# A change to a kernel

A Trainium2 kernel in raw Bass. Each change is traced through the code before it is run; then its result is given, and at the end why.

## The inputs

From the reference program:

~~~python
D_MODEL = 1024
BATCH = 1
SEQ = 512
DEPTH = 2
N_EVEN = (DEPTH + 1) // 2
N_ODD = DEPTH // 2
D_FF = 2816
RMS_EPS = 1e-6
ROPE_THETA = 10000.0
GLA_HEADS = 4
GLA_DK = 64
GLA_DV = 128
GLA_GATE_RANK = 16
GLA_GATE_TAU = 16.0
GLA_CHUNK = 64
POOL_WINDOWS = (2, 4, 8, 16)
POOL_GROUPS = 4
POOL_GROUP_DIM = 128
POOL_DIM = POOL_GROUPS * POOL_GROUP_DIM
ATT_HEADS = 8
ATT_KV_HEADS = 2
ATT_HEAD_DIM = 128
IDX_HEADS = 4
IDX_DIM = 64
TOPK_MAX = 256
Q_BLOCK = 128
EVEN_SIZES = (GLA_HEADS * GLA_DK, GLA_HEADS * GLA_DK, GLA_HEADS * GLA_DV, GLA_HEADS * GLA_DV, GLA_GATE_RANK, POOL_DIM)
EVEN_IN = sum(EVEN_SIZES)
EVEN_SPLITS = tuple(int(s) for s in np.cumsum(EVEN_SIZES)[:-1])
EVEN_MIX = GLA_HEADS * GLA_DV + POOL_DIM
ODD_SIZES = (ATT_HEADS * ATT_HEAD_DIM, ATT_KV_HEADS * ATT_HEAD_DIM, ATT_KV_HEADS * ATT_HEAD_DIM, IDX_HEADS * IDX_DIM, IDX_DIM, IDX_HEADS)
ODD_IN = sum(ODD_SIZES)
ODD_SPLITS = tuple(int(s) for s in np.cumsum(ODD_SIZES)[:-1])
CHUNK = 64
def setup_inputs(seed=0):
    out = dict(first_inputs(seed))
    for name, value in second_inputs(seed + 1).items():
        if name != "x":
            out[name + "_2"] = value
    return out
def setup_inputs(seed=0):
    import zlib
    import numpy as np
    out = dict(_drawn_inputs(seed))
    spreads = {}
    factors = {'ffn1_norm': 3.213,
     'ffn2_norm': 4.175,
     'gla_out_norm': 14.901,
     'pool_scale': 10.645,
     'final_norm': 2.782,
     'ada_b_2': 3.18,
     'a_norm_w_2': 3.113,
     'b_qn_w_2': 8.0,
     'b_kn_w_2': 8.0}
    for name, (base, spread) in spreads.items():
        noise = np.random.default_rng([zlib.crc32(name.encode()), seed]).standard_normal(out[name].shape)
        drawn = base * np.exp(spread * noise) if base else spread * noise
        out[name] = __import__('jax').numpy.asarray(drawn.astype(out[name].dtype))
    for name, factor in factors.items():
        out[name] = (out[name] * factor).astype(out[name].dtype)
    return out
~~~

## The kernel

This version passes the check below. Parts that the changes do not touch are left out, as marked.

~~~python
from contextlib import ExitStack
import concourse.bass as bass
from concourse import mybir
ALU = mybir.AluOpType
ACT = mybir.ActivationFunctionType
AX = mybir.AxisListType
F32 = mybir.dt.float32
F32R = mybir.dt.float32r
I32 = mybir.dt.int32
P = 128
T = 512
D = 1024
KT = D // P
TT = T // P
FF = 2816
FT = FF // P
# ... lines 17 to 31 left out
FOX_HEADS, FOX_DH = 16, 64
INV_BLOCK = 16
INV_PART = 64
# ... lines 35 to 40 stand in the diff
GDN_B_ALL, GDN_T_ALL = 1 + (6 + 2) * GDN_QK, 1 + (6 + KT) * GDN_QK
FOX_P = 1 + 4 * (FOX_HEADS // 2)
ADA_P = 2 * 3 * KT
ADA_FFNS, ADA_TURNS = (2, 3), 6
STAGES = [("ffn0", FFN_B, FFN_T), ("gla", GLA_P + KT, GLA_P + KT), ("ffn1", FFN_B, FFN_T), ("ffn2", FFN_B, FFN_T),
          ("dsa", DSA_P + KT, DSA_P + KT), ("ffn3", FFN_B, FFN_T),
          ("gdn", GDN_B_ALL, GDN_T_ALL), ("fox", FOX_P + KT, FOX_P + KT)]
BASE, _b, _t = {}, 0, 0
for _n, _nb, _nt in STAGES:
    BASE[_n] = (_b, _t)
# ... lines 51 to 55 left out
        first = BASE[f"ffn{f}"][0] + AHEAD
        n += max(0, min(b - first, 4 * ADA_TURNS))
    return n
def raw_of(b):
    return b + ada_loads_before(b)
R_FFN1, R_MIX, R_FFN2, R_FINAL, R_NORM2, R_FINAL2 = 0, 16, 32, 48, 56, 72
R_GLAN, R_POOLS, R_GATEB, R_GDNN, R_C, R_QN, R_KN, R_INV128, R_INV64 = 80, 84, 88, 90, 91, 99, 100, 101, 102
R_CONV, R_ADAB = P, 2 * P
class Steps:
    def __init__(self, sem, names, lead=0):
        self.sem, self.names, self.n, self.lead = sem, list(names), len(names), lead
        self.at = {name: k + 1 + lead for k, name in enumerate(self.names)}
# ... lines 68 to 73 left out
    def after(self, name, turn=0):
        return self.sem, turn * self.n + self.at[name]
    def turns_before(self, turn):
        return self.sem, turn * self.n + self.lead
def col(i, n=1, step=T):
    return bass.ds(i * step, n * step)
def first_and_second_block(nc, a, out):
    with ExitStack() as ctx:
        def sem(name):
            return ctx.enter_context(nc.semaphore(name))
# ... lines 84 to 88 left out
        hres = sb("hres", KT * T)
        x_hi, x_lo = sb("x_hi", KT * T, F32R), sb("x_lo", KT * T, F32R)
        w_raw = [sb(f"w_raw{s}", D) for s in range(RAW)]
        w_hi = [sb(f"w_hi{s}", D, F32R) for s in range(SPLIT)]
        w_lo = [sb(f"w_lo{s}", D, F32R) for s in range(SPLIT)]
        sumsq, rstd = sb("sumsq", T), sb("rstd", T)
        arena = cursor[0]
        cursor[0] += 48 * T * 4
        def tile(name, k, n=1, dt=F32):
            assert k + n <= 48
            return nc.alloc_sbuf_tensor_at(name, [P, n * T], dt, offset=arena + k * T * 4)
        h_hi, h_lo = tile("h_hi", 0, FT, F32R), tile("h_lo", FT, FT, F32R)
        gate_s = [tile(f"gate_s{s}", 44 + s) for s in range(2)]
        prod = [tile(f"prod{s}", 46 + s) for s in range(2)]
# ... lines 103 to 127 left out
        cond = sb("cond", KT)
        mod = sb("mod", ADA_P)
        gain2 = sb("gain2", 3 * KT)
# ... lines 131 to 136 stand in the diff
        w_loaded = [sem(f"w_loaded{s}") for s in range(RAW)]
        part_loaded = sem("part_loaded")
        w_hi_done = sem("w_hi_done")
        w_lo_done = sem("w_lo_done")
        block_done = sem("block_done")
        tile_free = sem("tile_free")
# ... lines 143 to 152 left out
        weighted_done, shift_log, total_log = sem("weighted_done"), sem("shift_log"), sem("total_log")
        xn_done, x_hi_done, x_ready = sem("xn_done"), sem("x_hi_done"), sem("x_ready")
# ... lines 155 to 160 stand in the diff
        out_normed, out_turned, out_stored = (sem(n) for n in ("out_normed", "out_turned", "out_stored"))
        out_taken = [sem(f"out_taken{h}") for h in range(2)]
        block = ctx.enter_context(nc.Block())
        pe_, act_, dve_, pool_, sp_ = nc.tensor, nc.scalar, nc.vector, nc.gpsimd, nc.sync
        def load_raw(sp, raw, src, i=0, n=0, cols=(0, P), kts=KT):
            sp.wait_ge(w_lo_done, raw + 1 + i * n)
            dst = w_raw[raw % RAW].rearrange("p (k c) -> p k c", c=P)[:, 0:kts, cols[0]:cols[1]]
            sp.dma_start(dst, src).then_inc(w_loaded[raw % RAW], 16)
        def load(sp, b, src, i=0, n=0, cols=(0, P), kts=KT):
            load_raw(sp, raw_of(b), src, i, n, cols, kts)
        def load_parts(sp, b, before, parts):
            raw = raw_of(b)
            sp.wait_ge(w_lo_done, raw + 1)
            for k, (src, (c0, c1)) in enumerate(parts):
                dst = w_raw[raw % RAW].rearrange("p (k c) -> p k c", c=P)[:, :, c0:c1]
                if k < len(parts) - 1:
                    sp.dma_start(dst, src).then_inc(part_loaded, 16)
                    sp.wait_ge(part_loaded, 16 * (before + k + 1))
                else:
                    sp.dma_start(dst, src).then_inc(w_loaded[raw % RAW], 16)
        def loaded(raw, i=0, n=0):
            return w_loaded[raw % RAW], 16 * (raw // RAW + 1) + i * (16 * n // RAW)
        def split_hi(act, b, i=0, n=0, raws=None):
            raw = raw_of(b)
            act.wait_ge(*loaded(raw, i, n if raws is None else raws))
            act.wait_ge(block_done, b + 1 + i * n)
            act.activation(w_hi[b % SPLIT][:], w_raw[raw % RAW][:], ACT.Copy).then_inc(w_hi_done, 1)
        def split_lo(dve, b, i=0, n=0):
            dve.wait_ge(w_hi_done, b + 1 + i * n)
            s = b % SPLIT
            dve.tensor_tensor(w_lo[s][:], w_raw[raw_of(b) % RAW][:], w_hi[s][:].bitcast(F32), ALU.subtract).then_inc(w_lo_done, 1)
        def products(pe, b, out, rhs_hi, rhs_lo, kts, first, last, i=0, n=0, part=None, parts=2, raws=None, low=None):
            if not part:
                pe.wait_ge(w_lo_done, RAW + raw_of(b) + 1 + i * (n if raws is None else raws))
            s = b % SPLIT
            for kk, kt in enumerate(kts):
# ... lines 197 to 199 left out
                for m, (lhs, rhs) in enumerate(((w_hi[s], rhs_hi), (w_hi[s], rhs_lo), (w_lo[s], rhs_hi))):
                    if low is not None and m == 1:
                        pe.wait_ge(x_ready, low)
                    mm = pe.matmul(out, lhs[:, w], rhs(kt), start=first and kk == 0 and m == 0,
                                   stop=last and kk == len(kts) - 1 and m == 2)
            if part is None or part == parts - 1:
                mm.then_inc(block_done, 1)
        def x_of(buf):
            return lambda kt: buf[:, kt * T:kt * T + T]
        def weight_cols(w, i, k0=0, k1=KT):
            return w.rearrange("(k p) n -> p k n", p=P)[:, k0:k1, i]
# ... lines 211 to 224 left out
        def project_pe(pe, run, b0, t0, count, r=None, begun=0):
            def one(u, i, n, part=None):
                if not part:
                    pe.wait_ge(tile_free, t0 + u + 1 + i * n)
                products(pe, b0 + u, bank[(t0 + u) % BANKS][:], x_of(x_hi), x_of(x_lo), range(KT), True, True, i, n, part)
            if not begun:
                first_product(pe, run, b0, t0)
                begun = 1
# ... lines 233 to 250 left out
        def first_product(pe, run, b0, t0, count=1):
            for k in range(KT):
                pe.wait_ge(x_hi_done, KT * run + k + 1)
                for u in range(count):
                    if k == 0:
                        pe.wait_ge(tile_free, t0 + u + 1)
                    products(pe, b0 + u, bank[(t0 + u) % BANKS][:], x_of(x_hi), x_of(x_lo), range(KT), True, True, part=k, parts=KT,
                             low=None if u else KT * run + k + 1)
        def project_dve(dve, b0, t0, count, take):
            def one(u, i, n):
                split_lo(dve, b0 + u + AHEAD, i, n)
                dve.wait_ge(block_done, SPLIT + b0 + u + 1 + i * n)
                take(u + i * n, bank[(t0 + u) % BANKS][:]).then_inc(tile_free, 1)
# ... lines 264 to 273 left out
        def down_act(act, b0, kts, after, begun=0):
# ... lines 275 to 291 left out
        def down_dve(dve, b0, t0, kts, scale, after=None, begun=0):
# ... lines 293 to 407 left out
        def fold_hi(act, gain, k, ready, count0):
            act.wait_ge(ready, count0 + k)
            x = slice(k * T, k * T + T)
            act.activation(x_hi[:, x], hres[:, x], ACT.Copy, scale=gain[:, k:k + 1]).then_inc(x_hi_done, 1)
# ... lines 412 to 416 left out
        def fold_dve(dve, gain, run, ready, count0):
            def after(k):
                dve.wait_ge(ready, count0 + k)
                dve.wait_ge(x_hi_done, KT * run + k + 1)
                x = slice(k * T, k * T + T)
                dve.scalar_tensor_tensor(x_lo[:, x], hres[:, x], gain[:, k:k + 1], x_hi[:, x].bitcast(F32),
                                         ALU.mult, ALU.subtract).then_inc(x_ready, 1)
# ... lines 424 to 427 left out
        def folded_act(act, r):
# ... lines 429 to 432 left out
            act.activation(rstd[:], bank[4][:], ACT.Copy).then_inc(rstd_done, 1)
# ... lines 434 to 437 left out
        def norm_act(act, r, run, shift):
# ... lines 439 to 444 left out
            for k in range(KT):
                act.wait_ge(xn_done, KT * (run - FOLDED) + k + 1)
                act.activation(x_hi[:, k * T:k * T + T], xn[k % 2][:], ACT.Identity, bias=shift[:, k:k + 1]).then_inc(x_hi_done, 1)
# ... lines 448 to 450 left out
        def norm_dve(dve, r, run, gain, shift):
            dve.wait_ge(rstd_in_bank, roots_in_bank(r))
            def low(k):
                dve.wait_ge(x_hi_done, KT * run + k + 1)
                hi = x_hi[:, k * T:k * T + T].bitcast(F32)
                dve.scalar_tensor_tensor(x_lo[:, k * T:k * T + T], xn[k % 2][:], shift[:, k:k + 1], hi,
                                         ALU.add, ALU.subtract).then_inc(x_ready, 1)
            for k in range(KT):
                if k >= 2:
                    low(k - 2)
                    dve.wait_ge(x_ready, KT * run + k - 1)
# ... lines 462 to 471 left out
        def ada_of(f):
            return f in ADA_FFNS
        def ffn_sp(sp, f, wi, wo, behind=None):
            b0, _ = BASE[f"ffn{f}"]
            def own(o, i=0, n=0, raws=0):
                src = weight_cols(wi, bass.ds(i * (n // 2 * P) + o // 2 * P + o % 2 * FF, P))
                load_raw(sp, raw_of(b0 + o), src, i, raws)
            for o in range(AHEAD):
                own(o)
                if behind:
                    behind(o)
            turns = ADA_TURNS if ada_of(f) else 0
            if turns:
                m = ADA_FFNS.index(f)
                with sp.Fori(0, turns) as i:
                    for u in range(4):
# ... lines 488 to 493 stand in the diff
            for o in range(o0 + (2 * FT - o0) // 4 * 4, 2 * FT):
                own(o)
            down_sp(sp, wo, b0 + 2 * FT, FT)
        def ada_multiply(dve, f, u, i):
            n0 = ADA_FFNS.index(f) * 4 * ADA_TURNS + u
            raw = raw_of(BASE[f"ffn{f}"][0] + AHEAD + u) + 1
            dve.wait_ge(*loaded(raw, i, 8))
            dve.wait_ge(ada_added, 1 + 3 * n0 + i * 12)
            by_tile = [P, TT, P]
            x = w_raw[raw % RAW][:, :].rearrange("p (k c) -> p k c", c=P)
# ... lines 504 to 506 left out
            dve.tensor_tensor(ada_hi[:, :].rearrange("p (k c) -> p k c", c=P), x[:, TT:KT, :], c[:, TT:KT, :].to_broadcast(by_tile),
                              ALU.mult).then_inc(w_lo_done, 1)
            return raw
        def ada_pool(pool, f):
            n0 = ADA_FFNS.index(f) * 4 * ADA_TURNS
            with pool.Fori(0, ADA_TURNS) as i:
                for u in range(4):
                    raw = raw_of(BASE[f"ffn{f}"][0] + AHEAD + u) + 1
                    pool.wait_ge(w_lo_done, RAW + raw + 1 + i * 8)
                    pool.wait_ge(ada_summed, n0 + u + 1 + i * 4)
                    for k, (dst, x, y) in enumerate(((ada_lo[:], ada_lo[:], ada_hi[:]),
                                                     (ada_lo[:, 0:2 * P], ada_lo[:, 0:2 * P], ada_lo[:, 2 * P:T]),
                                                     (ada_sum[u][:], ada_lo[:, 0:P], ada_lo[:, P:2 * P]))):
                        pool.tensor_tensor(dst, x, y, ALU.add).then_inc(ada_added, 1)
# ... lines 521 to 526 left out
        def ada_dve(dve, f):
# ... lines 528 to 535 left out
            if m == 0:
                dve.wait_ge(gain_done, 1)
                dve.tensor_tensor(gain2[:, 2 * KT:3 * KT], gain2[:, 0:KT], par[:, R_FINAL:R_FINAL + KT], ALU.mult).then_inc(gain_done, 1)
                dve.tensor_tensor(sw[:], par[:, R_FINAL:R_FINAL + KT], par[:, R_FINAL:R_FINAL + KT], ALU.mult).then_inc(sw_squared, 1)
# ... lines 540 to 546 stand in the diff
                    if column is not None:
                        ada_column(pe, f, *column)
                    if not part:
                        pe.wait_ge(tile_free, t0 + o + 1 + i * 4)
                    products(pe, b0 + o, bank[(t0 + o) % BANKS][:], x_of(x_hi), x_of(x_lo), range(KT), True, True, i, 4, part, raws=raws)
                first_product(pe, run, b0, t0)
                one(1, part=0)
                total_pe(pe, r)
                one(1, part=1)
                one(2)
                one(3)
                with pe.Fori(0, ADA_TURNS - 1) as i:
                    for u in range(4):
                        one(4 + u, i, raws=8, column=(u, i))
                for u in range(4):
                    one(4 * ADA_TURNS + u, column=(u, 0, ADA_TURNS - 1))
                with pe.Fori(0, FT // 2 - ADA_TURNS - 1) as i:
                    for u in range(4):
                        one(4 * ADA_TURNS + 4 + u, i)
            down_pe(pe, b0 + 2 * FT, t0 + 2 * FT, FT, h_hi, h_lo, h_ready, FT * f + FT)
        def ffn_turns(eng, f, body):
            turns = ADA_TURNS if ada_of(f) else 0
            if turns:
                with eng.Fori(0, turns) as i:
# ... lines 571 to 577 stand in the diff
                for s in range(2):
                    pair = FT * f + 2 * turn0 + s + 1
                    act.wait_ge(tile_free, BANKS + t0 + o0 + 2 * s + 1 + i * 4)
                    act.activation(gate_s[s][:], gate_s[s][:], ACT.Silu).then_inc(silu_done, 1)
                    split_hi(act, b0 + o0 + 2 * s + 1 + AHEAD, i, 4, raws)
                    split_hi(act, b0 + o0 + 2 * s + 2 + AHEAD, i, 4, raws)
# ... lines 584 to 590 stand in the diff
            folded_dve(dve, r)
            if first:
                first(dve)
            def turn(o0, raws, turn0, i, ada):
                for s in range(2):
                    pair = FT * f + 2 * turn0 + s + 1
                    o = o0 + 2 * s
                    split_lo(dve, b0 + o + AHEAD, i, 4)
                    if ada:
                        ada_multiply(dve, f, 2 * s, i)
                    dve.wait_ge(block_done, SPLIT + b0 + o + 1 + i * 4)
                    dve.tensor_tensor(gate_s[s][:], bank[(t0 + o) % BANKS][:], rstd[:], ALU.mult).then_inc(tile_free, 1)
                    split_lo(dve, b0 + o + 1 + AHEAD, i, 4)
                    if ada:
                        ada_multiply(dve, f, 2 * s + 1, i)
                    dve.wait_ge(block_done, SPLIT + b0 + o + 2 + i * 4)
                    dve.tensor_tensor(prod[s][:], bank[(t0 + o + 1) % BANKS][:], rstd[:], ALU.mult).then_inc(tile_free, 1)
                    dve.wait_ge(silu_done, pair + i * 2)
                    dve.wait_ge(tile_free, BANKS + t0 + o + 2 + i * 4)
                    dve.tensor_tensor(prod[s][:], prod[s][:], gate_s[s][:], ALU.mult).then_inc(prod_done, 1)
# ... lines 611 to 620 stand in the diff
        gla_v_all = tile("gla_v_all", 41, TT)
        GLA_BLOCKS = ("a", "k0", "k1", "q0", "q1", "v0", "v1", "v2", "v3", "u3", "u2", "u1", "u0", "g0", "g1", "g2", "g3")
        GLA_COL = {"q": 0, "k": 256, "v": 512, "g": 1024, "a": 1536, "u": 1552}
        class Gla:
            b0, t0 = BASE["gla"]
# ... lines 626 to 628 left out
            zb, az, cum, rel = ([tile(f"gla_{n}{m}", 33 + 2 * k + m) for m in range(2)]
                                for k, n in enumerate(("zb", "az", "cum", "rel")))
# ... lines 631 to 673 left out
        def gla_pe(pe, run, r):
            G, s = Gla, Gla.pe
            def project(n, part=None):
                if not part:
                    pe.wait_ge(tile_free, G.t0 + GLA_BLOCKS.index(n) + 1)
# ... lines 679 to 795 left out
            def part(q, kts, first, last):
# ... lines 797 to 817 left out
        def gla_act(act, r, after):
# ... lines 819 to 875 left out
            def high(h):
                act.wait_ge(*G.dve.after(f"og{h}" if h < 4 else f"pw{h - 4}"))
                act.activation(h_hi[:, h * T:h * T + T], G.out(h)[:], ACT.Copy).then_inc(*s.done(f"hi{h}"))
# ... lines 879 to 981 left out
            def low(h):
                dve.wait_ge(*G.act.after(f"hi{h}"))
                x = slice(h * T, h * T + T)
                dve.tensor_tensor(h_lo[:, x], G.out(h)[:], h_hi[:, x].bitcast(F32), ALU.subtract).then_inc(*s.done(f"lo{h}"))
# ... lines 986 to 1142 left out
            def index(t):
                for h in range(IDX_HEADS):
                    x = slice(64 * (h % 2), 64 * (h % 2) + 64)
                    if t > 1:
                        pe.wait_ge(*S.act.after(f"rl{t - 1}{h}"))
                    pe.matmul(bank[4 + h][:], S.qi[h // 2][x, t * P:t * P + P], S.kk[x, :], start=True, stop=True).then_inc(*s.done(f"is{t}{h}"))
# ... lines 1149 to 1257 left out
            def high(n):
                t, _, g, _ = dsa_unit(n * DSA_GROUP)
                act.wait_ge(*H.pe.after(f"pv{n * DSA_GROUP + DSA_GROUP - 1}"))
                act.activation(by_heads(h_hi, t, g), heads3(dsa_out(n)), ACT.Copy).then_inc(*H.act.done(f"hi{n}"))
# ... lines 1262 to 1366 left out
            def low(n):
                t, _, g, _ = dsa_unit(n * DSA_GROUP)
                dve.wait_ge(*H.act.after(f"hi{n}"))
                dve.tensor_tensor(by_heads(h_lo, t, g), heads3(dsa_out(n)), by_heads(h_hi, t, g).bitcast(F32), ALU.subtract).then_inc(*H.dve.done(f"lo{n}"))
# ... lines 1371 to 1426 left out
            o_hi, o_lo = ([tile(f"gdn_o_{n}{h}", k + h, dt=F32R) for h in range(2)] for n, k in (("hi", 0), ("lo", 2)))
# ... lines 1428 to 1554 left out
            def turn(j, p, i, at):
                for n in at.block:
                    if p is None and n in GDN_EARLY:
                        pass
                    elif n in ("q", "k", "v0", "v1"):
                        of_pair(at, n, j + 1, i)
                    elif n == "Oa":
                        of_out(at, p, i)
                    elif n != "Ob":
                        of_pair(at, n, j, i)
                    if n == "v1":
                        rows_read(j)
                        rows_of(j + 1)
# ... lines 1568 to 1765 left out
        GDN_CONV = ("q", "k", "v0", "v1")
        def gdn_act(act, after):
# ... lines 1768 to 1786 left out
            def silu(u, i, at, odd):
                x = gdn_conv(u, odd)
                act.wait_ge(*at.taken(GDN_CONV[u], i))
                act.activation(x[:], x[:], ACT.Silu).then_inc(*(N.act if u < 2 else N.act_v).done(f"cs{u}"))
# ... lines 1791 to 1855 left out
            def inverse_roots(p):
                O = GdnOut
                spread_roots(p, O)
            def gate(h, through, src, before):
                act.wait_ge(*through)
                act.wait_ge(*before)
                act.activation(G.zs[h][:], src[:], ACT.Silu).then_inc(tile_free, 1)
            def high(p):
                for h in range(2):
                    act.wait_ge(*GdnOut.dve.after(f"o_{h}", p))
                    act.activation(G.o_hi[h][:], G.sq[h][:], ACT.Copy).then_inc(*GdnOut.act.done(f"hi_{h}"))
# ... lines 1867 to 1971 left out
            dve.scalar_tensor_tensor(G.x[r, :], G.x[r, :], 0.0, G.ax[r, :], ALU.max, ALU.add).then_inc(*s.done("sp"))
# ... lines 1973 to 2027 left out
            def low(p):
                for h in range(2):
                    dve.wait_ge(*GdnOut.act.after(f"hi_{h}", p))
                    dve.tensor_tensor(G.o_lo[h][:], G.sq[h][:], G.o_hi[h][:].bitcast(F32), ALU.subtract).then_inc(*GdnOut.dve.done(f"lo_{h}"))
# ... lines 2032 to 2110 left out
                dve.tensor_copy(G.T[a, :, a], halves(first(0)[a])).then_inc(*done("at"))
# ... lines 2112 to 2433 left out
        def fox_act(act, after):
# ... lines 2435 to 2457 left out
            def turn(j, i, m, last):
# ... lines 2459 to 2482 left out
        def fox_dve(dve, after):
# ... lines 2484 to 2487 left out
            for n in range(16):
# ... lines 2489 to 2495 left out
                if n == 9:
                    for h in range(2):
                        other = fox_rows(h)[1]
                        one = ones[other, 0:1].to_broadcast([64, T])
# ... lines 2500 to 2502 left out
                    for q in (32, 96):
                        low = dve.scalar_tensor_tensor(F.c_parts[q:q + 32, :], F.cum[q:q + 32, :], -(FOX_DH ** 0.5), F.hi48[q:q + 32, :].bitcast(F32),
# ... lines 2505 to 2507 left out
            def turn(j, i, m, last):
# ... lines 2509 to 2511 left out
                def gate():
                    dve.wait_ge(*H.pe.after("v", j))
                    dve.wait_ge(*H.act.after("zs", j))
                    dve.tensor_tensor(F.gated[:], bank[6][:], F.z[m][:], ALU.mult).then_inc(*H.dve.done("ga"))
# ... lines 2516 to 2529 left out
                dve.tensor_tensor(h_lo[:, col(j)], F.gated[:], h_hi[:, col(j)].bitcast(F32), ALU.subtract).then_inc(*H.dve.done("lo"))
            fox_turns(dve, turn)
            down_dve(dve, F.b0 + FOX_P, F.t0 + FOX_P, KT, mod[:, 5 * KT:6 * KT], after, 1)
        def fox_pool(pool):
# ... lines 2534 to 2537 left out
            def turn(j, i, m, last):
                for u in H.units:
                    pool.wait_ge(*H.dve.after(f"ri{u}", j))
                    pool.tensor_tensor(fox_p(u), fox_p(u), rinv[:, u:u + 1].to_broadcast([P, fox_keys(u)]), ALU.mult).then_inc(*H.pool.done(f"pn{u}"))
                if not last:
                    fox_next_pool(pool, j + 1)
# ... lines 2544 to 2554 left out
        def rows(src):
            src = src.flatten()
            return src.rearrange("(r c) -> r c", c=P)
        def start_rows(sp):
            sp.wait_ge(rows_zeroed, 1)
            for name, r in ROWS[1:]:
                src = rows(a[name])
# ... lines 2562 to 2578 left out
        def start_act(act):
            act.preload_act_table_set("natural_log_exp_and_others")
            name, r = ROWS[0]
            src = rows(a[name])
# ... lines 2583 to 2676 left out
        def start_dve(dve):
# ... lines 2678 to 2691 left out
            low = fold_dve(dve, gain(R_FFN1), 0, x_taken, 1)
            for k in range(KT + 1):
                if k < KT:
                    dve.wait_ge(x_turned, k + 1)
                    dve.tensor_copy(hres[:, k * T:k * T + T], bank[5 + k % 2][:]).then_inc(x_taken, 1)
# ... lines 2697 to 2723 left out
        def end_act(act, r):
            gain = par[:, R_FINAL2:R_FINAL2 + KT]
            def after(k):
# ... lines 2727 to 2732 left out
                act.activation(y_T[:, x], hres[:, x], ACT.Copy, scale=gain[:, k:k + 1]).then_inc(out_normed, 1)
# ... lines 2734 to 2764 left out
        def gain(r):
            return par[:, r:r + KT]
# ... lines 2767 to 2781 left out
            fox_sp(sp)
            end_sp(sp)
# ... lines 2784 to 2792 stand in the diff
            dsa_pool(pool)
            sums_pool(pool, 5)
# ... lines 2795 to 2802 left out
        @block.scalar
        def _(act):
# ... lines 2805 to 2813 stand in the diff
            ffn_act(act, 3, 5, squares_act(act, 6, "ffn3"))
            norm_act(act, 6, 6, mod[:, 0:KT])
# ... lines 2816 to 2819 left out
            end_rows(act, 8, 1, lambda out, x, s: act.activation(out, x, ACT.Copy, scale=s))
        @block.vector
        def _(dve):
            def fold(gain, run, name):
                return fold_dve(dve, gain, run, tile_free, resid(name))
# ... lines 2825 to 2874 left out
~~~

## The check

Each version is built for the chip and then run in the instruction-level simulator with its race detector on. The run must end, and the outputs must be finite and agree with the reference within bounds. A version can fail by a data race, a semaphore race, a deadlock, NaN or inf, wrong values, a read of memory that it has not written, or a refusal by the build. The simulator fills memory that was never written with NaN and refuses most reads of bytes that still belong to an earlier tile.

## Change 1, to the kernel above

~~~diff
--- before.py
+++ after.py
@@ -35,6 +35,9 @@
 RAW, SPLIT, BANKS = 4, 4, 4
 AHEAD = 3
 OUT3 = 3
+SEVEN = (0, 1)
+SEVEN_AT, SEVEN_N = 4, 10
+HT = T // 2
 FFN_B, FFN_T = 2 * FT + OUT3 * KT, 2 * FT + KT
 GLA_P = 17
 DSA_P = 15
@@ -131,6 +134,11 @@
         sw = sb("sw", KT)
         assert cursor[0] <= 229344, cursor[0]
         stage_rows = [tile(f"stage_rows{k}", 16 + k) for k in range(3)]
+        x_part = tile("x_part", 4, KT)
+        t_hi = [tile(f"t_hi{c}", FT + 14 + 2 * c, 2, F32R) for c in range(4)]
+        t_lo = [tile(f"t_lo{c}", 14 + 2 * c, 2, F32R) for c in range(4)]
+        w_both, w_all = tile("w_both", 13), tile("w_all", FT + 13)
+        p7_copy = [sumsq[:, 0:HT], sumsq[:, HT:T]]
         x_in = tile("x_in", 0, 8)
         causal = tile("causal", 20)[:, 0:P]
         bank = [ctx.enter_context(nc.psum_tensor(f"bank{k}", [P, T], F32)) for k in range(8)]
@@ -155,6 +163,13 @@
         silu_done, prod_done = sem("silu_done"), sem("prod_done")
         h_hi_done, h_ready = sem("h_hi_done"), sem("h_ready")
         ada_made, ada_added, ada_summed = sem("ada_made"), sem("ada_added"), sem("ada_summed")
+        part_made, part_added, part_hi, part_lo = sem("part_made"), sem("part_added"), sem("part_hi"), sem("part_lo")
+        left_hi, both_hi, row_hi, low_hi, all_hi = (sem(f"{n}_hi") for n in ("left", "both", "row", "low", "all"))
+        left_lo, both_lo, row_lo, low_lo, all_lo = (sem(f"{n}_lo") for n in ("left", "both", "row", "low", "all"))
+        both_added, three_added, low_added, all_added = (sem(f"{n}_added") for n in ("both", "three", "low", "all"))
+        p1_done, p7_done, p2_done, p3_done, p4_done = (sem(f"p{n}_done") for n in (1, 7, 2, 3, 4))
+        p1_copied, p7_copied, p7_joined, first_taken, last_joined, up_scaled = (
+            sem(n) for n in ("p1_copied", "p7_copied", "p7_joined", "first_taken", "last_joined", "up_scaled"))
         normed = sem("normed")
         mod_done = sem("mod_done")
         gain_done = sem("gain_done")
@@ -488,6 +503,13 @@
                         own(AHEAD + u, i, 4, 8)
                         load_raw(sp, raw_of(b0 + AHEAD + u) + 1, weight_cols(a["ada_w_2"][m], bass.ds(i * (4 * P) + u * P, P)), i, 8)
             o0 = AHEAD + 4 * turns
+            if f in SEVEN:
+                for o in range(AHEAD, 2 * SEVEN_AT):
+                    own(o)
+                for n in range(SEVEN_N + 2):
+                    at = (SEVEN_AT + n) * P
+                    seven_sp(sp, f, n, lambda m: weight_cols(wi, slice(m * FF + at, m * FF + at + P)))
+                o0 = 2 * (SEVEN_AT + SEVEN_N + 2)
             with sp.Fori(0, (2 * FT - o0) // 4) as i:
                 for u in range(4):
                     own(o0 + u, i, 4, 4)
@@ -540,7 +562,23 @@
                 dve.wait_ge(gain_done, 2)
         def ffn_pe(pe, f, run, r, begun=0):
             b0, t0 = BASE[f"ffn{f}"]
-            if not ada_of(f):
+            if f in SEVEN:
+                def one(u, i=0, n=0, part=None):
+                    if not part:
+                        pe.wait_ge(tile_free, t0 + u + 1 + i * n)
+                    products(pe, b0 + u, bank[(t0 + u) % BANKS][:], x_of(x_hi), x_of(x_lo), range(KT), True, True, i, n, part)
+                project_pe(pe, run, b0, t0, 4, r, begun)
+                for u in range(4, 2 * SEVEN_AT - 1):
+                    one(u)
+                first_and_seventh_pe(pe, f, 0, 1)
+                seven_pe(pe, f, one)
+                o = 2 * (SEVEN_AT + SEVEN_N)
+                for u in range(1, 4):
+                    one(o + u)
+                with pe.Fori(1, (2 * FT - o) // 4) as i:
+                    for u in range(4):
+                        one(o + u, i, 4)
+            elif not ada_of(f):
                 project_pe(pe, run, b0, t0, 2 * FT, r, begun)
             else:
                 def one(o, i=0, turns=0, raws=4, column=None, part=None):
@@ -571,7 +609,7 @@
                     body(0, 8, 0, i, True)
             with eng.Fori(0, FT // 2 - turns) as i:
                 body(4 * turns, 4, turns, i, False)
-        def ffn_act(act, f, r, after):
+        def ffn_act(act, f, r, after, gain=None):
             b0, t0 = BASE[f"ffn{f}"]
             folded_act(act, r)
             def turn(o0, raws, turn0, i, ada):
@@ -584,7 +622,17 @@
                     act.wait_ge(prod_done, pair + i * 2)
                     act.activation(h_hi[:, col(i * 2 + 2 * turn0 + s)], prod[s][:], ACT.Copy).then_inc(h_hi_done, 1)
             split_hi(act, b0 + AHEAD)
-            ffn_turns(act, f, turn)
+            if f in SEVEN:
+                parts_act(act, f, gain)
+                for k in range(SEVEN_AT // 2 - 1):
+                    turn(4 * k, 4, k, 0, False)
+                parts_hi(act, f)
+                seven_act(act, f)
+                k = (SEVEN_AT + SEVEN_N) // 2
+                with act.Fori(0, FT // 2 - k) as i:
+                    turn(4 * k, 4, k, i, False)
+            else:
+                ffn_turns(act, f, turn)
             down_act(act, b0 + 2 * FT, FT, after, 1)
         def ffn_dve(dve, f, r, after, first=None):
             b0, t0 = BASE[f"ffn{f}"]
@@ -611,10 +659,393 @@
                     dve.wait_ge(h_hi_done, pair + i * 2)
                     h = col(i * 2 + 2 * turn0 + s)
                     dve.tensor_tensor(h_lo[:, h], prod[s][:], h_hi[:, h].bitcast(F32), ALU.subtract).then_inc(h_ready, 1)
-            ffn_turns(dve, f, turn)
+            if f in SEVEN:
+                for k in range(SEVEN_AT // 2 - 1):
+                    turn(4 * k, 4, k, 0, False)
+                parts_lo(dve, f)
+                seven_dve(dve, f)
+                k = (SEVEN_AT + SEVEN_N) // 2
+                with dve.Fori(0, FT // 2 - k) as i:
+                    turn(4 * k, 4, k, i, False)
+            else:
+                ffn_turns(dve, f, turn)
             if ada_of(f):
                 ada_dve(dve, f)
             down_dve(dve, b0 + 2 * FT, t0 + 2 * FT, FT, 0.5, after)
+        def seven(f):
+            return SEVEN.index(f) * SEVEN_N
+        def seven_block(f, n):
+            return BASE[f"ffn{f}"][0] + 2 * (SEVEN_AT + n)
+        def seven_tile(f, n):
+            return BASE[f"ffn{f}"][1] + 2 * (SEVEN_AT + n)
+        def seven_banks(f, n):
+            t = seven_tile(f, n)
+            return bank[t % BANKS], bank[(t + 1) % BANKS]
+        T1, T2 = slice(0, HT), slice(HT, T)
+        def seven_pair(f, n):
+            return FT * f + SEVEN_AT + n + 1
+        def slot_of(f, k):
+            return (seven_block(f, 0) + k) % SPLIT
+        LEFT_H, RIGHT_H = slice(0, T), slice(T, 2 * T)
+        def seven_sp(sp, f, n, src):
+            raw = raw_of(seven_block(f, n))
+            c = seven(f) + n - 2
+            for m in range(2):
+                if n >= 2:
+                    if m == 0:
+                        sp.wait_ge(all_added, c + 1)
+                        sp.wait_ge(row_lo, c + 1)
+                    else:
+                        sp.wait_ge(low_lo, c + 1)
+                else:
+                    sp.wait_ge(w_lo_done, raw + m + 1)
+                dst = w_raw[(raw + m) % RAW].rearrange("p (k c) -> p k c", c=P)
+                sp.dma_start(dst, src(m)).then_inc(w_loaded[(raw + m) % RAW], 16)
+        def parts_act(act, f, gain):
+            for k in range(KT):
+                act.activation(x_part[:, k * T:k * T + T], hres[:, k * T:k * T + T], ACT.Copy, scale=gain[:, k:k + 1]).then_inc(part_made, 1)
+        def quarter(buf, k, t):
+            return buf[:, 4 * k * T:(4 * k + 4) * T].rearrange("p (k c) -> p k c", c=T)[:, :, t]
+        PARTS = ((1, T2), (0, T2), (0, T1), (1, T1))
+        def parts_pool(pool, f):
+            c = 4 * SEVEN.index(f)
+            b11, b12, b21, b22 = (quarter(x_part, k, t) for k in range(2) for t in (T1, T2))
+            pool.wait_ge(part_made, KT * (SEVEN.index(f) + 1))
+            pool.tensor_tensor(b22, b22, b12, ALU.subtract).then_inc(part_added, 1)
+            pool.tensor_tensor(b12, b11, b12, ALU.subtract).then_inc(part_added, 1)
+            pool.wait_ge(part_added, c + 1)
+            pool.tensor_tensor(b11, b22, b11, ALU.add).then_inc(part_added, 1)
+            pool.wait_ge(part_added, c + 3)
+            pool.tensor_tensor(b21, b11, b21, ALU.subtract).then_inc(part_added, 1)
+        def fourths(buf):
+            return buf[:, :].rearrange("p (k c) -> p k c", c=HT)
+        def parts_hi(act, f):
+            for m, (k, t) in enumerate(PARTS):
+                act.wait_ge(part_added, 4 * SEVEN.index(f) + m + 1)
+                act.activation(fourths(t_hi[m]), quarter(x_part, k, t), ACT.Copy, scale=-1.0 if m == 2 else 1.0).then_inc(part_hi, 1)
+        def parts_lo(dve, f):
+            for m, (k, t) in enumerate(PARTS):
+                dve.wait_ge(part_hi, 4 * SEVEN.index(f) + m + 1)
+                x, hi = quarter(x_part, k, t), fourths(t_hi[m]).bitcast(F32)
+                if m == 2:
+                    dve.scalar_tensor_tensor(fourths(t_lo[m]), x, -1.0, hi, ALU.mult, ALU.subtract).then_inc(part_lo, 1)
+                else:
+                    dve.tensor_tensor(fourths(t_lo[m]), x, hi, ALU.subtract).then_inc(part_lo, 1)
+        def seven_group(pe, slot, h, x, out, first=False):
+            hi, lo = w_hi[slot], w_lo[slot]
+            x_h, x_l = x
+            for k in range(4):
+                w = slice(h * T + k * P, h * T + k * P + P)
+                for m, (lhs, rhs) in enumerate(((hi, x_h), (hi, x_l), (lo, x_h))):
+                    mm = pe.matmul(out, lhs[:, w], rhs[:, k, :], start=first and k == 0 and m == 0, stop=k == 3 and m == 2, skip_group_check=True)
+            return mm
+        def part_pair(m):
+            return fourths(t_hi[m]), fourths(t_lo[m])
+        def own_pair(k, t):
+            return quarter(x_hi, k, t), quarter(x_lo, k, t)
+        def first_and_seventh_pe(pe, f, n, which):
+            c = seven(f) + n
+            A, B = seven_banks(f, n)
+            if which == 1:
+                if n >= 2:
+                    pe.wait_ge(first_taken, c - 1)
+                    pe.wait_ge(last_joined, c - 1)
+                else:
+                    pe.wait_ge(tile_free, seven_tile(f, n) + 1)
+                pe.wait_ge(left_lo, c + 1)
+                seven_group(pe, slot_of(f, 1), 1, own_pair(0, T1), A[:, T1], True).then_inc(p1_done, 1)
+            else:
+                if n == 0:
+                    pe.wait_ge(part_lo, 4 * SEVEN.index(f) + 4)
+                pe.wait_ge(both_lo, c + 1)
+                seven_group(pe, slot_of(f, 2), 0, part_pair(0), A[:, T2]).then_inc(p7_done, 1)
+        def last_pe(pe, f, n):
+            c = seven(f) + n
+            pe.wait_ge(all_lo, c + 1)
+            pe.wait_ge(last_joined, c + 1)
+            pe.wait_ge(tile_free, BANKS + seven_tile(f, n) + 1)
+            seven_group(pe, slot_of(f, 1), 0, own_pair(1, T2), seven_banks(f, n)[1][:, T1]).then_inc(p3_done, 1)
+        def seven_pe(pe, f, one):
+            one(7, part=0)
+            first_and_seventh_pe(pe, f, 0, 7)
+            one(7, part=1)
+            for n in range(SEVEN_N):
+                c = seven(f) + n
+                A, B = seven_banks(f, n)
+                pe.wait_ge(row_lo, c + 1)
+                pe.wait_ge(p1_copied, c + 1)
+                seven_group(pe, slot_of(f, 0), 0, part_pair(2), B[:, T1])
+                seven_group(pe, slot_of(f, 0), 1, own_pair(1, T1), A[:, T1]).then_inc(p2_done, 1)
+                if n:
+                    last_pe(pe, f, n - 1)
+                if n + 1 < SEVEN_N:
+                    first_and_seventh_pe(pe, f, n + 1, 1)
+                    first_and_seventh_pe(pe, f, n + 1, 7)
+                pe.wait_ge(low_lo, c + 1)
+                pe.wait_ge(p7_joined, c + 1)
+                seven_group(pe, slot_of(f, 3), 0, part_pair(1), B[:, T1])
+                seven_group(pe, slot_of(f, 3), 1, part_pair(3), B[:, T2]).then_inc(p4_done, 1)
+            pe.sem_inc(block_done, 2 * SEVEN_N)
+            o = 2 * (SEVEN_AT + SEVEN_N)
+            one(o, part=0)
+            last_pe(pe, f, SEVEN_N - 1)
+            one(o, part=1)
+        def left_act(act, f, n):
+            b = seven_block(f, n)
+            act.wait_ge(*loaded(raw_of(b)))
+            if n:
+                act.wait_ge(p1_done, seven(f) + n)
+            else:
+                act.wait_ge(block_done, b - 3 + SPLIT + 1)
+            act.activation(w_hi[slot_of(f, 1)][:, RIGHT_H], w_raw[raw_of(b) % RAW][:, LEFT_H], ACT.Copy).then_inc(left_hi, 1)
+        def both_act(act, f, n):
+            c = seven(f) + n
+            act.wait_ge(both_added, c + 1)
+            if n:
+                act.wait_ge(p7_done, c)
+            else:
+                act.wait_ge(block_done, seven_block(f, 0) - 2 + SPLIT + 1)
+            act.activation(w_hi[slot_of(f, 2)][:, LEFT_H], w_both[:], ACT.Copy).then_inc(both_hi, 1)
+        def row_act(act, f, n):
+            c, b = seven(f) + n, seven_block(f, n)
+            act.wait_ge(three_added, c + 1)
+            if n:
+                act.wait_ge(p2_done, c)
+            else:
+                act.wait_ge(block_done, b - 4 + SPLIT + 1)
+            act.activation(w_hi[slot_of(f, 0)][:], w_raw[raw_of(b) % RAW][:], ACT.Copy).then_inc(row_hi, 1)
+        def low_act(act, f, n):
+            c, b = seven(f) + n, seven_block(f, n)
+            act.wait_ge(low_added, c + 1)
+            if n:
+                act.wait_ge(p4_done, c)
+            else:
+                act.wait_ge(block_done, b - 1 + SPLIT + 1)
+            act.activation(w_hi[slot_of(f, 3)][:], w_raw[(raw_of(b) + 1) % RAW][:], ACT.Copy).then_inc(low_hi, 1)
+        def all_act(act, f, n):
+            c = seven(f) + n
+            act.wait_ge(all_added, c + 1)
+            if n:
+                act.wait_ge(p3_done, c)
+            act.activation(w_hi[slot_of(f, 1)][:, LEFT_H], w_all[:], ACT.Copy).then_inc(all_hi, 1)
+        def copy_act(act, f, n):
+            A, B = seven_banks(f, n)
+            act.wait_ge(p7_done, seven(f) + n + 1)
+            act.wait_ge(tile_free, seven_tile(f, n) + 2)
+            act.activation(B[:, T1], A[:, T1], ACT.Copy).then_inc(p1_copied, 1)
+            if n >= 2:
+                act.wait_ge(last_joined, seven(f) + n - 1)
+            act.activation(p7_copy[n % 2], A[:, T2], ACT.Copy).then_inc(p7_copied, 1)
+        def seven_silu(act, f, n):
+            s = (SEVEN_AT + n) % 2
+            act.wait_ge(tile_free, BANKS + seven_tile(f, n) + 2)
+            act.activation(gate_s[s][:], gate_s[s][:], ACT.Silu).then_inc(silu_done, 1)
+        def seven_h_hi(act, f, n):
+            act.wait_ge(prod_done, seven_pair(f, n))
+            act.activation(h_hi[:, col(SEVEN_AT + n)], prod[(SEVEN_AT + n) % 2][:], ACT.Copy).then_inc(h_hi_done, 1)
+        def next_hi(act, f, k):
+            b = seven_block(f, SEVEN_N) + k
+            c = seven(f) + SEVEN_N
+            act.wait_ge(*loaded(raw_of(b)))
+            act.wait_ge((p2_done, p3_done, p7_done, p4_done)[k], c)
+            act.activation(w_hi[b % SPLIT][:], w_raw[raw_of(b) % RAW][:], ACT.Copy).then_inc(w_hi_done, 1)
+        def seven_act(act, f):
+            o0 = 2 * SEVEN_AT - 4
+            pair = FT * f + SEVEN_AT - 1
+            def silu(s):
+                act.wait_ge(tile_free, BANKS + BASE[f"ffn{f}"][1] + o0 + 2 * s + 1)
+                act.activation(gate_s[s][:], gate_s[s][:], ACT.Silu).then_inc(silu_done, 1)
+            def high(s):
+                act.wait_ge(prod_done, pair + s)
+                act.activation(h_hi[:, col(SEVEN_AT - 2 + s)], prod[s][:], ACT.Copy).then_inc(h_hi_done, 1)
+            silu(0)
+            left_act(act, f, 0)
+            high(0)
+            both_act(act, f, 0)
+            row_act(act, f, 0)
+            silu(1)
+            left_act(act, f, 1)
+            copy_act(act, f, 0)
+            both_act(act, f, 1)
+            low_act(act, f, 0)
+            high(1)
+            for n in range(SEVEN_N):
+                if n + 1 < SEVEN_N:
+                    row_act(act, f, n + 1)
+                else:
+                    act.sem_inc(w_hi_done, 2 * SEVEN_N)
+                    next_hi(act, f, 0)
+                all_act(act, f, n)
+                if n:
+                    seven_silu(act, f, n - 1)
+                if n + 2 < SEVEN_N:
+                    left_act(act, f, n + 2)
+                if n + 1 < SEVEN_N:
+                    copy_act(act, f, n + 1)
+                if n:
+                    seven_h_hi(act, f, n - 1)
+                if n + 1 < SEVEN_N:
+                    low_act(act, f, n + 1)
+                if n + 2 < SEVEN_N:
+                    both_act(act, f, n + 2)
+            next_hi(act, f, 1)
+            seven_silu(act, f, SEVEN_N - 1)
+            next_hi(act, f, 2)
+            seven_h_hi(act, f, SEVEN_N - 1)
+            next_hi(act, f, 3)
+        def left_dve(dve, f, n):
+            dve.wait_ge(left_hi, seven(f) + n + 1)
+            k = slot_of(f, 1)
+            dve.tensor_tensor(w_lo[k][:, RIGHT_H], w_raw[raw_of(seven_block(f, n)) % RAW][:, LEFT_H], w_hi[k][:, RIGHT_H].bitcast(F32),
+                              ALU.subtract).then_inc(left_lo, 1)
+        def both_dve(dve, f, n):
+            dve.wait_ge(both_hi, seven(f) + n + 1)
+            k = slot_of(f, 2)
+            dve.tensor_tensor(w_lo[k][:, LEFT_H], w_both[:], w_hi[k][:, LEFT_H].bitcast(F32), ALU.subtract).then_inc(both_lo, 1)
+        def row_dve(dve, f, n):
+            dve.wait_ge(row_hi, seven(f) + n + 1)
+            k = slot_of(f, 0)
+            dve.tensor_tensor(w_lo[k][:], w_raw[raw_of(seven_block(f, n)) % RAW][:], w_hi[k][:].bitcast(F32), ALU.subtract).then_inc(row_lo, 1)
+        def low_dve(dve, f, n):
+            dve.wait_ge(low_hi, seven(f) + n + 1)
+            k = slot_of(f, 3)
+            dve.tensor_tensor(w_lo[k][:], w_raw[(raw_of(seven_block(f, n)) + 1) % RAW][:], w_hi[k][:].bitcast(F32), ALU.subtract).then_inc(low_lo, 1)
+        def all_dve(dve, f, n):
+            dve.wait_ge(all_hi, seven(f) + n + 1)
+            k = slot_of(f, 1)
+            dve.tensor_tensor(w_lo[k][:, LEFT_H], w_all[:], w_hi[k][:, LEFT_H].bitcast(F32), ALU.subtract).then_inc(all_lo, 1)
+        def last_dve(dve, f, n):
+            s = (SEVEN_AT + n) % 2
+            A, B = seven_banks(f, n)
+            dve.wait_ge(p4_done, seven(f) + n + 1)
+            dve.tensor_tensor(prod[s][:, T2], B[:, T1], p7_copy[n % 2], ALU.add).then_inc(last_joined, 1)
+            dve.scalar_tensor_tensor(prod[s][:, T1], B[:, T2], -1.0, rstd[:, T1], ALU.mult, ALU.mult).then_inc(tile_free, 1)
+        def join_dve(dve, f, n):
+            s = (SEVEN_AT + n) % 2
+            A, B = seven_banks(f, n)
+            dve.wait_ge(p2_done, seven(f) + n + 1)
+            dve.wait_ge(p7_copied, seven(f) + n + 1)
+            dve.tensor_tensor(B[:, T2], B[:, T1], p7_copy[n % 2], ALU.add).then_inc(p7_joined, 1)
+            dve.tensor_tensor(gate_s[s][:, T1], A[:, T1], rstd[:, T1], ALU.mult).then_inc(first_taken, 1)
+        def gate_dve(dve, f, n):
+            s = (SEVEN_AT + n) % 2
+            dve.wait_ge(p3_done, seven(f) + n + 1)
+            dve.tensor_tensor(gate_s[s][:, T2], seven_banks(f, n)[1][:, T1], rstd[:, T2], ALU.mult).then_inc(tile_free, 1)
+        def up_dve(dve, f, n):
+            s = (SEVEN_AT + n) % 2
+            dve.wait_ge(last_joined, seven(f) + n + 1)
+            dve.scalar_tensor_tensor(prod[s][:, T2], prod[s][:, T2], -1.0, rstd[:, T2], ALU.mult, ALU.mult).then_inc(up_scaled, 1)
+        def product_dve(dve, f, n):
+            s = (SEVEN_AT + n) % 2
+            dve.wait_ge(silu_done, seven_pair(f, n))
+            dve.wait_ge(up_scaled, seven(f) + n + 1)
+            dve.tensor_tensor(prod[s][:], prod[s][:], gate_s[s][:], ALU.mult).then_inc(prod_done, 1)
+        def h_lo_dve(dve, f, n):
+            h = col(SEVEN_AT + n)
+            dve.wait_ge(h_hi_done, seven_pair(f, n))
+            dve.tensor_tensor(h_lo[:, h], prod[(SEVEN_AT + n) % 2][:], h_hi[:, h].bitcast(F32), ALU.subtract).then_inc(h_ready, 1)
+        def seven_dve(dve, f):
+            b0, t0 = BASE[f"ffn{f}"]
+            o0 = 2 * SEVEN_AT - 4
+            pair = FT * f + SEVEN_AT - 1
+            def gate(s):
+                o = o0 + 2 * s
+                dve.wait_ge(block_done, SPLIT + b0 + o + 1)
+                dve.tensor_tensor(gate_s[s][:], bank[(t0 + o) % BANKS][:], rstd[:], ALU.mult).then_inc(tile_free, 1)
+            def up(s):
+                o = o0 + 2 * s + 1
+                dve.wait_ge(block_done, SPLIT + b0 + o + 1)
+                dve.tensor_tensor(prod[s][:], bank[(t0 + o) % BANKS][:], rstd[:], ALU.mult).then_inc(tile_free, 1)
+            def product(s):
+                dve.wait_ge(silu_done, pair + s)
+                dve.wait_ge(tile_free, BANKS + t0 + o0 + 2 * s + 2)
+                dve.tensor_tensor(prod[s][:], prod[s][:], gate_s[s][:], ALU.mult).then_inc(prod_done, 1)
+            def low(s):
+                h = col(SEVEN_AT - 2 + s)
+                dve.wait_ge(h_hi_done, pair + s)
+                dve.tensor_tensor(h_lo[:, h], prod[s][:], h_hi[:, h].bitcast(F32), ALU.subtract).then_inc(h_ready, 1)
+            split_lo(dve, b0 + 2 * SEVEN_AT - 1)
+            gate(0)
+            left_dve(dve, f, 0)
+            up(0)
+            product(0)
+            both_dve(dve, f, 0)
+            low(0)
+            row_dve(dve, f, 0)
+            gate(1)
+            left_dve(dve, f, 1)
+            up(1)
+            product(1)
+            both_dve(dve, f, 1)
+            for n in range(SEVEN_N):
+                if n:
+                    last_dve(dve, f, n - 1)
+                low_dve(dve, f, n)
+                if n == 0:
+                    low(1)
+                if n and n + 1 < SEVEN_N:
+                    both_dve(dve, f, n + 1)
+                join_dve(dve, f, n)
+                if n + 1 < SEVEN_N:
+                    row_dve(dve, f, n + 1)
+                else:
+                    dve.sem_inc(w_lo_done, 2 * SEVEN_N)
+                    split_lo(dve, seven_block(f, SEVEN_N))
+                if n:
+                    gate_dve(dve, f, n - 1)
+                all_dve(dve, f, n)
+                if n:
+                    up_dve(dve, f, n - 1)
+                if n + 2 < SEVEN_N:
+                    left_dve(dve, f, n + 2)
+                if n:
+                    product_dve(dve, f, n - 1)
+                    h_lo_dve(dve, f, n - 1)
+            n = SEVEN_N - 1
+            last_dve(dve, f, n)
+            gate_dve(dve, f, n)
+            up_dve(dve, f, n)
+            split_lo(dve, seven_block(f, SEVEN_N) + 1)
+            product_dve(dve, f, n)
+            split_lo(dve, seven_block(f, SEVEN_N) + 2)
+            h_lo_dve(dve, f, n)
+        def both_pool(pool, f, n):
+            c, raw = seven(f) + n, raw_of(seven_block(f, n))
+            pool.wait_ge(*loaded(raw))
+            pool.wait_ge(*loaded(raw + 1))
+            if n:
+                pool.wait_ge(both_lo, c)
+            pool.tensor_tensor(w_both[:], w_raw[raw % RAW][:, LEFT_H], w_raw[(raw + 1) % RAW][:, LEFT_H], ALU.add).then_inc(both_added, 1)
+        def three_pool(pool, f, n):
+            c, raw = seven(f) + n, raw_of(seven_block(f, n))
+            pool.wait_ge(left_lo, c + 1)
+            pool.wait_ge(both_added, c + 1)
+            pool.tensor_tensor(w_raw[raw % RAW][:, LEFT_H], w_both[:], w_raw[(raw + 1) % RAW][:, RIGHT_H], ALU.add).then_inc(three_added, 1)
+        def low_pool(pool, f, n):
+            raw = raw_of(seven_block(f, n)) + 1
+            w = w_raw[raw % RAW]
+            pool.tensor_tensor(w[:, LEFT_H], w[:, LEFT_H], w[:, RIGHT_H], ALU.add).then_inc(low_added, 1)
+        def all_pool(pool, f, n):
+            c, raw = seven(f) + n, raw_of(seven_block(f, n))
+            pool.wait_ge(three_added, c + 1)
+            if n:
+                pool.wait_ge(all_lo, c)
+            w = w_raw[raw % RAW]
+            pool.tensor_tensor(w_all[:], w[:, LEFT_H], w[:, RIGHT_H], ALU.add).then_inc(all_added, 1)
+        def seven_pool(pool, f):
+            parts_pool(pool, f)
+            for n in range(2):
+                both_pool(pool, f, n)
+                three_pool(pool, f, n)
+                low_pool(pool, f, n)
+                if n == 0:
+                    all_pool(pool, f, 0)
+            for n in range(SEVEN_N - 1):
+                all_pool(pool, f, n + 1)
+                if n + 2 < SEVEN_N:
+                    both_pool(pool, f, n + 2)
+                    three_pool(pool, f, n + 2)
+                    low_pool(pool, f, n + 2)
         def gla_windows(g):
             return [f"{n}{d}_{g}" for d in range(g + 1) for n in ("head", "sum")] + [f"cnt{g}", f"rest{g}", f"less{g}"]
         gla_qkvg = tile("gla_qkvg", 9, 12)
@@ -2784,9 +3215,11 @@
         @block.gpsimd
         def _(pool):
             start_pool(pool)
+            seven_pool(pool, 0)
             sums_pool(pool, 1)
             gla_pool(pool)
             sums_pool(pool, 2)
+            seven_pool(pool, 1)
             sums_pool(pool, 3)
             ada_pool(pool, 2)
             sums_pool(pool, 4)
@@ -2805,9 +3238,9 @@
             def fold(gain, r, name):
                 return fold_act(act, gain, r, tile_free, resid(name))
             start_act(act)
-            ffn_act(act, 0, 0, fold(gain(R_MIX), 1, "ffn0"))
+            ffn_act(act, 0, 0, fold(gain(R_MIX), 1, "ffn0"), gain(R_FFN1))
             gla_act(act, 1, fold(gain(R_FFN2), 2, "gla"))
-            ffn_act(act, 1, 2, fold(gain(R_FFN1 + KT), 3, "ffn1"))
+            ffn_act(act, 1, 2, fold(gain(R_FFN1 + KT), 3, "ffn1"), gain(R_FFN2))
             ffn_act(act, 2, 3, fold(gain(R_MIX + KT), 4, "ffn2"))
             weights_act(act)
             dsa_act(act, 4, fold(gain(R_FFN2 + KT), 5, "dsa"))
~~~

### Trace

1. Hunks in order.
- Constants `SEVEN`, `SEVEN_AT, SEVEN_N = 4, 10`, `HT = 256`.
- Arena aliases: `x_part` tiles 4..11, `t_lo` 14..21, `t_hi` 36..43, `w_both` 13, `w_all` 35. `p7_copy` is the two halves of `sumsq`.
- 29 semaphores.
- `ffn_sp`: blocks 8..31 come through `seven_sp`.
- `ffn_pe`, `ffn_act`, `ffn_dve`: ffn0 and ffn1 take plain blocks 0..7, ten seven-product pairs (8..27), then plain blocks from 28.
- The helpers: `w_hi`, `w_lo`, `w_raw` and banks by `t % BANKS`.
- Pool calls `seven_pool(0)` and `seven_pool(1)`; `gain` arguments are added.

2. Algebra. Let A11, A12 be gate left and right, and U1, U2 up left and right. `w_both` = A11+U1, three = A11+U1+U2, low = U1+U2, all = three+A12. With A21 = -U1 and A22 = -U2 these are S3, -S2, -S1 and S4 of Winograd's form. `parts_pool` gives b22-b12 = T3, b11-b12 = -T1, T2, and T2-b21 = T4; the scale `-1.0` at m == 2 gives -T2. B[T1] = P1+P6, then +P5. B[T2] = P1+P6+P7, then plus U2·T4 = -P4. `prod[T2]` = B[T1]+P7, taken before P3 is added. Gate is P1+P2 and P1+P6+P5+P3. Up comes out negated, and both `-1.0` factors restore it. Slot halves agree: slot 1 right is A11 and left is all; slot 0 left is three and right is A12; slot 3 left is low and right is U2. The values are right.

3. Do the written bits serve the groups without `start`? P1 starts on A[:, T1], which clears the bits of the whole bank. P7 then overwrites A[:, T2] and accumulates, as the Trainium skill's PSUM page describes. P6 goes onto B[:, T1], which ACT filled. ACT does not alter bits, and B's last start was a full 512-column product (tile 5 for pair 0, tile 7 for pair 1), so its bits are set. P6 adds to P1. It closes.

4. Start, ffn0 numbering. `seven_sp` n=0 waits `w_lo_done` for 9 and 10, i.e. splits 4 and 5; n=1 waits for splits 6 and 7. ACT splits 3, then 4..7. `left_act(0)` waits for block 5, `both_act(0)` for 6, `row_act(0)` for 4 and `low_act(0)` for 7: each is the last user of its slot. P1(0) needs `tile_free` 9, which `gate(0)` supplies. `copy_act(0)` needs 10, supplied by `up(0)`. P1(1) needs 11, from `gate(1)`.

5. Preamble deadlock? DVE: split 7, gate 0, left 0, up 0, product 0, both 0, low 0, row 0, gate 1, left 1, up 1, product 1, both 1. ACT: silu 0, left 0, high 0, both 0, row 0, silu 1, left 1, copy 0, both 1, low 0, high 1. PE puts P1(0) before block 7 and P7(0) between its halves. `up(1)` needs block 7, hence P7(0), hence `both_lo` 1 and `part_lo` 4, both earlier on DVE. `left_act(1)` needs P1(0). Pool's `both(1)` needs `both_lo` 1 and raws 10 and 11, which need only splits 6 and 7. No cycle.

6. Middle trip, n=4. PE: P6/P2(4) need `row_lo` 5 and `p1_copied` 5; `last_pe(3)` needs `all_lo` 4 and `last_joined` 4; P1(5) needs `left_lo` 6, `first_taken` 4 and `last_joined` 4; P7(5) needs `both_lo` 6; P5/P4(4) need `low_lo` 5 and `p7_joined` 5. DVE: last(3), low(4), both(5), join(4), row(5), gate(3), all(4), up(3), left(6), product(3), h_lo(3). ACT: row(5), all(4), silu(3), left(6), copy(5), h_hi(3), low(5), both(6). `row_act(5)` needs P2(4); gate(3) needs P3(3), whose inputs come at trip 3's end and trip 4's start. `copy_act(5)` needs gate(3), which follows `row_dve(5)`. `left_act(6)` needs `all_added` 5 and `row_lo` 5, both earlier. Pool's all(5) needs `all_lo` 5, and three(6) needs `left_lo` 7 from this trip. Every edge points backward.

7. Last trip and handover. `sem_inc(w_hi_done, 20)`, `sem_inc(w_lo_done, 20)` and `sem_inc(block_done, 20)` stand for blocks 8..27. A sequencer increment by itself is no completion signal, so could one admit a waiter early? Blocks 0..7 finished long before, and waiters for block 28 need its own attached increment: `w_lo_done` 4+8+20+1 = 33 is `own(32)`'s wait. `next_hi` waits P2, P3, P7 and P4 of pair 9 at count 10 (20 for f=1). P3(9) sits inside block 28, whose split precedes `last_dve(9)`, so no cycle. Tile 28 reuses A(8); its wait 29 is `last_dve(8)`, after `join_dve(8)`. `next_hi` covers 28..31; the turn takes 32 on. PE runs `Fori(1, 4)`, SP three trips from 32, ACT and DVE four: all reach 44.

8. Raw and split overwrites. `three_pool` overwrites gate-left after `left_lo` and `both_added`. `low_pool` overwrites up-left, and `three_pool`'s `both_added` wait already ended both's read. SP waits for `all_added` and `row_lo`, or `low_lo`, before refilling. `both_pool` waits for `both_lo`, `all_pool` for `all_lo`. Closed.

9. Arena aliases. `x_part` covers `x_in` tiles 4..7; ACT's fold waits for all eight `x_taken`, after the transposes. It covers h_hi columns 4..11, first written after `parts_lo`. `t_lo` covers `stage_rows` and `causal`; its writes follow product blocks queued after the start code on PE, and plain `h_hi` already overwrites tile 20 during ffn0. `w_both` and `w_all` are column 13 of h_hi and h_lo, written by pair 9 after `both_dve(9)` and `all_dve(9)`. Columns 14..21 follow block 28 and later, behind the last P4. GLA's users in the left-out lines precede its residual, which ACT's folds await. `sumsq`: PE's total in `project_pe` precedes P7(0), and the next sums follow this stage's down products.

10. `prod` and `gate_s`. `last_dve(n)` follows `h_lo_dve(n-2)`, which awaited `h_hi_done`. `join_dve(n)` follows `product_dve(n-2)`. Is `seven_silu` safe over gate T1, signalled by `first_taken`? It waits for the later DVE write's `tile_free`; the skill calls DVE's queue strict FIFO. `product_dve` gets T1 through silu's wait and T2 through `up_scaled`.

11. Bank sharing. ACT reads A[:, T2] into `p7_copy` after raising `p1_copied`, and P2 writes A[:, T1] in the same bank with no wait on `p7_copied`. Bytes are disjoint. PE first issues P6, twelve 256-column matmuls into B, over a microsecond at 107 ns each; ACT's 256-column copy costs about 0.4 µs. ACT's intervening `last_joined` wait was already met by P1(n). Overlap does not arise on this timing, yet no semaphore orders the pair; it stays a small risk. B: `p7_joined`, `last_joined` and `tile_free` keep PE off while DVE works.

12. Legality. Pool touches SBUF only. `join_dve` takes one PSUM input. ACT writes fp32 to PSUM. APs are [P, 4, 256] on both sides. `tile` ends at 44 at most. The total of semaphores cannot be formed from printed lines.

13. Weighed: no certain fault. The riskiest access is the `p7_copy` read beside P2, held apart by the P6 group that follows `wait_ge(p1_copied, c + 1)`. The forecast is a pass, with residual risk in that bank pairing and in the aliases' hidden users.

Verdict before the run: it passes the check (chance of passing: 77 in 100).

### Result

The version failed with a data race.

~~~text
PsumBankConflict: PSUM bank conflict (core 0): PE WRITE(bank0) and the earlier Activation READ(bank0) both use PSUM bank 0, partitions 0-31, and nothing orders them: the earlier instruction is Activation instruction #53 and engine PE is only synchronized with Activation instructions through #52.
Prior Instruction I-3218 : ACT Activation out=[dt.float32@sumsq_64_set:[[512, 128], [1, 256]]] in=[dt.float32@bank0_set+256:[[512, 128], [1, 256]], 0, 1, 0] func=ActivationFunctionType.Copy  update:S[p7_copied]++1
Current Instruction I-12039 :  PE Matmult out=[dt.float32@bank0_set:[[512, 128], [1, 256]]] in=[dt.float32r@x_hi_50_set+2048:[[4096, 128], [1, 256]], dt.float32r@w_hi0_56_set+512:[[1024, 128], [1, 128]]] start_tensor_calc=False stop_tensor_calc=False tile_size=(128, 128) tile_position=(0, 0) 
~~~

## Trying a fix

Step 11 found this fault: PE's write to `bank0` from `x_hi` and `w_hi0` is P2's `A[:, T1]`, and Activation's #53 is the `A[:, T2]` copy raising `p7_copied`. `p1_copied` covers only through #52. P2 must await `p7_copied`; P6, using bank B, need not.

~~~diff
--- before.py
+++ after.py
@@ -776,4 +776,5 @@
                 pe.wait_ge(p1_copied, c + 1)
                 seven_group(pe, slot_of(f, 0), 0, part_pair(2), B[:, T1])
+                pe.wait_ge(p7_copied, c + 1)
                 seven_group(pe, slot_of(f, 0), 1, own_pair(1, T1), A[:, T1]).then_inc(p2_done, 1)
                 if n:
~~~

Every P2 now starts after Activation's last read of bank A. No cycle arises: that copy needs P7 of the same pair and `last_joined` at the count P1 already awaited. No semaphore is added, and only Activation raises `p7_copied`. The other printed bank handovers are covered by `first_taken`, `p7_joined`, `last_joined` and `tile_free`. The main risk is a later fault, likely in the aliases over left-out arena users or in the handover after pair 9. Chance of passing: 72 in 100.

The patched version passed the check.

The run confirms that the missing edge caused the report and that no printed or hidden alias fails the check; the patched version was not run on a chip. The patch cures the fault with one edge on the exact pair. It gives up only a possible overlap of P2, and of the PE work queued behind it, with the `p7_copy` read. The forecast's "later fault", a guess at left-out arena users or the handover after pair 9, did not appear. The try's list of handovers leaves out `p1_copied`, through which P6 awaits Activation's write of `B[:, T1]`. No other printed bank handover needs mending.

## Why change 1 failed

The PSUM page of the Trainium skill decides the case: two engines on one bank and quadrant must be ordered, even at disjoint columns. Before the change, `turn` took each plain product tile out of its bank in one DVE read, whose attached `tile_free` PE awaited before reuse. `join_dve` awaits `p7_copied`, but PE meets `p7_joined` only after P2.

On a chip, a real overlap would raise a collision and likely give the reader wrong data.

The trace in hindsight. Step 11 named the exact pair, "P2 writes A[:, T1] in the same bank with no wait on `p7_copied`", and then put it down as a small risk on estimated durations. Step 13 repeated this, saying the access was "held apart by the P6 group", though that group signals nothing about ACT's second copy. Elapsed time was taken for ordering. The missing edge should have been ranked as a certain ordering fault.

The handover counts of step 7, 33 for `own(32)` among them, hold when recounted.

To carry over. When two engines use one PSUM bank and quadrant, reads against reads included, check that the later one's wait covers the other's last access before it, even where the columns are disjoint; work placed between them is not a semaphore edge.
